# Start-up and tail of the two-layer hybrid-attention kernel: a second DMA issuing queue, a reordered split-product matmul loop, and a four-bank final output chunk

A Trainium2 kernel in Tile, reviewed for correctness before it was run.

## The reference

~~~python
import jax, jax.numpy as jnp
from jax import lax
import numpy as np
D_MODEL = 2048
BATCH = 1
SEQ = 256
DEPTH = 2
HEAD_DIM = 64
HALF_DIM = HEAD_DIM // 2
N_MIXERS = 4
N_HEADS_PER_MIXER = 8
MIX_WIDTH = N_MIXERS * N_HEADS_PER_MIXER * HEAD_DIM
IN_COLS = 4 * MIX_WIDTH + N_HEADS_PER_MIXER
N_QK_NORMED = 3
ROPE_THETA = 10000.0
RMS_EPS = 1e-6
Q_BLOCK = 128
DILATED_SEGMENTS = ((128, 1), (512, 4), (2048, 16))
MOBA_BLOCK = 256
MOBA_TOPK = 3
MOBA_Q_CHUNK = 64
NEG = -1e30
SCALE = HEAD_DIM ** -0.5
kernel_name = "hybrid_parallel_heads_dilated_stickbreak_moba_fox"
def rms_norm(x, g):
    xf = x.astype(jnp.float32)
    y = xf * lax.rsqrt(jnp.mean(xf * xf, axis=-1, keepdims=True) + RMS_EPS)
    return y * g.astype(jnp.float32)
def head_rms_norm(t, g):
    return t * lax.rsqrt(jnp.mean(t * t, axis=-1, keepdims=True) + RMS_EPS) * g.astype(jnp.float32)
def rope_tables(seq):
    inv = 1.0 / (ROPE_THETA ** (jnp.arange(0, HEAD_DIM, 2, dtype=jnp.float32) / HEAD_DIM))
    ang = jnp.arange(seq, dtype=jnp.float32)[:, None] * inv[None, :]
    return jnp.cos(ang), jnp.sin(ang)
def apply_rope(t, cos, sin):
    t1, t2 = t[..., :HALF_DIM], t[..., HALF_DIM:]
    return jnp.concatenate([t1 * cos - t2 * sin, t2 * cos + t1 * sin], axis=-1)
def banded_attention(q, k, v, span):
    L = q.shape[-2]
    lead = q.shape[:-2]
    nb = -(-L // Q_BLOCK)
    Lp = nb * Q_BLOCK
    pad = [(0, 0)] * len(lead) + [(0, Lp - L), (0, 0)]
    q, k, v = (jnp.pad(t, pad) for t in (q, k, v))
    qb = q.reshape(*lead, nb, Q_BLOCK, HEAD_DIM)
    kb = k.reshape(*lead, nb, Q_BLOCK, HEAD_DIM)
    vb = v.reshape(*lead, nb, Q_BLOCK, HEAD_DIM)
    zero = jnp.zeros_like(kb[..., :1, :, :])
    kwin = jnp.concatenate([jnp.concatenate([zero, kb[..., :-1, :, :]], axis=-3), kb], axis=-2)
    vwin = jnp.concatenate([jnp.concatenate([zero, vb[..., :-1, :, :]], axis=-3), vb], axis=-2)
    s = jnp.einsum('...nqd,...nkd->...nqk', qb, kwin) * SCALE
    blk = jnp.arange(nb)[:, None]
    qpos = blk * Q_BLOCK + jnp.arange(Q_BLOCK)[None, :]
    kpos = (blk - 1) * Q_BLOCK + jnp.arange(2 * Q_BLOCK)[None, :]
    dist = qpos[:, :, None] - kpos[:, None, :]
    mask = (dist >= 0) & (dist <= span) & (kpos[:, None, :] >= 0)
    s = jnp.where(mask, s, NEG)
    lse = jax.nn.logsumexp(s, axis=-1)
    p = jnp.exp(s - lse[..., None])
    o = jnp.einsum('...nqk,...nkd->...nqd', p, vwin)
    return o.reshape(*lead, Lp, HEAD_DIM)[..., :L, :], lse.reshape(*lead, Lp)[..., :L]
def dilated_attention(q, k, v):
    bsz, nh, seq, hd = q.shape
    outs, lses = [], []
    for window, dil in DILATED_SEGMENTS:
        L = seq // dil
        sub = lambda t: t.reshape(bsz, nh, L, dil, hd).swapaxes(2, 3)
        o, lse = banded_attention(sub(q), sub(k), sub(v), window // dil)
        outs.append(o.swapaxes(2, 3).reshape(bsz, nh, seq, hd))
        lses.append(lse.swapaxes(2, 3).reshape(bsz, nh, seq))
    w = jax.nn.softmax(jnp.stack(lses, axis=0), axis=0)
    return sum(w[i][..., None] * outs[i] for i in range(len(outs)))
def stick_breaking_attention(q, k, v):
    bsz, nh, seq, hd = q.shape
    kpos = jnp.arange(seq)
    def block(i):
        qi = lax.dynamic_slice_in_dim(q, i * Q_BLOCK, Q_BLOCK, axis=2)
        z = jnp.einsum('bhqd,bhkd->bhqk', qi, k) * SCALE
        qpos = i * Q_BLOCK + jnp.arange(Q_BLOCK)
        causal = kpos[None, :] < qpos[:, None]
        log_1mb = jnp.where(causal, jax.nn.log_sigmoid(-z), 0.0)
        after = lax.cumsum(log_1mb, axis=3, reverse=True) - log_1mb
        log_a = jnp.where(causal, jax.nn.log_sigmoid(z) + after, NEG)
        return jnp.einsum('bhqk,bhkd->bhqd', jnp.exp(log_a), v)
    out = lax.map(block, jnp.arange(seq // Q_BLOCK))
    return out.transpose(1, 2, 0, 3, 4).reshape(bsz, nh, seq, hd)
def moba_attention(q, k, v):
    bsz, nh, seq, hd = q.shape
    nblk = -(-seq // MOBA_BLOCK)
    sp = nblk * MOBA_BLOCK
    pad = [(0, 0), (0, 0), (0, sp - seq), (0, 0)]
    kb = jnp.pad(k, pad).reshape(bsz, nh, nblk, MOBA_BLOCK, hd)
    vb = jnp.pad(v, pad).reshape(bsz, nh, nblk, MOBA_BLOCK, hd)
    kmean = jnp.mean(kb, axis=3)
    topk = min(MOBA_TOPK, nblk)
    b_idx = jnp.arange(bsz)[:, None, None, None]
    h_idx = jnp.arange(nh)[None, :, None, None]
    blk_ids = jnp.arange(nblk)
    def chunk(i):
        start = i * MOBA_Q_CHUNK
        qi = lax.dynamic_slice_in_dim(q, start, MOBA_Q_CHUNK, axis=2)
        qpos = start + jnp.arange(MOBA_Q_CHUNK)
        qblk = qpos // MOBA_BLOCK
        gate = jnp.einsum('bhqd,bhnd->bhqn', qi, kmean)
        gate = jnp.where(blk_ids[None, :] < qblk[:, None], gate, NEG)
        _, sel = lax.top_k(gate, topk)
        valid = sel < qblk[None, None, :, None]
        ks = kb[b_idx, h_idx, sel]
        vs = vb[b_idx, h_idx, sel]
        s_sel = jnp.einsum('bhqd,bhqnkd->bhqnk', qi, ks) * SCALE
        s_sel = jnp.where(valid[..., None], s_sel, NEG).reshape(bsz, nh, MOBA_Q_CHUNK, topk * MOBA_BLOCK)
        own = start // MOBA_BLOCK
        k_own = lax.dynamic_index_in_dim(kb, own, axis=2, keepdims=False)
        v_own = lax.dynamic_index_in_dim(vb, own, axis=2, keepdims=False)
        s_own = jnp.einsum('bhqd,bhkd->bhqk', qi, k_own) * SCALE
        own_pos = own * MOBA_BLOCK + jnp.arange(MOBA_BLOCK)
        s_own = jnp.where(own_pos[None, :] <= qpos[:, None], s_own, NEG)
        p = jax.nn.softmax(jnp.concatenate([s_sel, s_own], axis=-1), axis=-1)
        p_sel = p[..., :topk * MOBA_BLOCK].reshape(bsz, nh, MOBA_Q_CHUNK, topk, MOBA_BLOCK)
        p_own = p[..., topk * MOBA_BLOCK:]
        return (jnp.einsum('bhqnk,bhqnkd->bhqd', p_sel, vs)
                + jnp.einsum('bhqk,bhkd->bhqd', p_own, v_own))
    out = lax.map(chunk, jnp.arange(seq // MOBA_Q_CHUNK))
    return out.transpose(1, 2, 0, 3, 4).reshape(bsz, nh, seq, hd)
def forgetting_attention(q, k, v, log_f):
    bsz, nh, seq, hd = q.shape
    cum = lax.cumsum(log_f, axis=2)
    kpos = jnp.arange(seq)
    def block(i):
        qi = lax.dynamic_slice_in_dim(q, i * Q_BLOCK, Q_BLOCK, axis=2)
        fi = lax.dynamic_slice_in_dim(cum, i * Q_BLOCK, Q_BLOCK, axis=2)
        s = jnp.einsum('bhqd,bhkd->bhqk', qi, k) * SCALE + fi[..., :, None] - cum[..., None, :]
        qpos = i * Q_BLOCK + jnp.arange(Q_BLOCK)
        s = jnp.where(kpos[None, :] <= qpos[:, None], s, NEG)
        return jnp.einsum('bhqk,bhkd->bhqd', jax.nn.softmax(s, axis=-1), v)
    out = lax.map(block, jnp.arange(seq // Q_BLOCK))
    return out.transpose(1, 2, 0, 3, 4).reshape(bsz, nh, seq, hd)
def setup_inputs(seed: int = 0) -> dict:
    key = jax.random.key(seed)
    ks = jax.random.split(key, 7)
    x = jax.random.normal(ks[0], (BATCH, SEQ, D_MODEL), jnp.float32)
    norm_gain = 1.0 + 0.02 * jax.random.normal(ks[1], (DEPTH, D_MODEL), jnp.float32)
    w_in = jax.random.normal(ks[2], (DEPTH, D_MODEL, IN_COLS), jnp.float32) * D_MODEL ** -0.5
    q_norm_gain = 1.0 + 0.02 * jax.random.normal(ks[3], (DEPTH, N_QK_NORMED, HEAD_DIM), jnp.float32)
    k_norm_gain = 1.0 + 0.02 * jax.random.normal(ks[4], (DEPTH, N_QK_NORMED, HEAD_DIM), jnp.float32)
    forget_bias = jax.random.uniform(ks[5], (DEPTH, N_HEADS_PER_MIXER), jnp.float32, 1.0, 5.0)
    w_out = jax.random.normal(ks[6], (DEPTH, MIX_WIDTH, D_MODEL), jnp.float32) * MIX_WIDTH ** -0.5
    return {"x": x, "norm_gain": norm_gain, "w_in": w_in, "q_norm_gain": q_norm_gain,
            "k_norm_gain": k_norm_gain, "forget_bias": forget_bias, "w_out": w_out}
def reference(x, norm_gain, w_in, q_norm_gain, k_norm_gain, forget_bias, w_out):
    bsz, seq, _ = x.shape
    cos, sin = rope_tables(seq)
    for layer in range(DEPTH):
        h = rms_norm(x, norm_gain[layer])
        proj = jnp.einsum('bsd,dc->bsc', h, w_in[layer].astype(jnp.float32))
        qkv = proj[..., :3 * MIX_WIDTH].reshape(bsz, seq, 3, N_MIXERS, N_HEADS_PER_MIXER, HEAD_DIM)
        qkv = qkv.transpose(2, 3, 0, 4, 1, 5)
        q, k, v = qkv[0], qkv[1], qkv[2]
        gate = proj[..., 3 * MIX_WIDTH:4 * MIX_WIDTH]
        log_f = jax.nn.log_sigmoid(proj[..., 4 * MIX_WIDTH:]
                                   + forget_bias[layer].astype(jnp.float32)).transpose(0, 2, 1)
        qn, kn = q_norm_gain[layer], k_norm_gain[layer]
        o_a = dilated_attention(apply_rope(head_rms_norm(q[0], qn[0]), cos, sin),
                                apply_rope(head_rms_norm(k[0], kn[0]), cos, sin), v[0])
        o_b = stick_breaking_attention(q[1], k[1], v[1])
        o_c = moba_attention(apply_rope(head_rms_norm(q[2], qn[1]), cos, sin),
                             apply_rope(head_rms_norm(k[2], kn[1]), cos, sin), v[2])
        o_d = forgetting_attention(head_rms_norm(q[3], qn[2]), head_rms_norm(k[3], kn[2]), v[3], log_f)
        y = jnp.stack([o_a, o_b, o_c, o_d], axis=1)
        y = y.transpose(0, 3, 1, 2, 4).reshape(bsz, seq, MIX_WIDTH)
        y = y * jax.nn.silu(gate)
        x = x + jnp.einsum('bsc,cd->bsd', y, w_out[layer].astype(jnp.float32)).astype(x.dtype)
    return x
_drawn_inputs = setup_inputs
def setup_inputs(seed=0):
    import zlib
    import numpy as np
    out = dict(_drawn_inputs(seed))
    spreads = {}
    factors = {'norm_gain': 5.144, 'q_norm_gain': 8.0, 'k_norm_gain': 8.0}
    for name, (base, spread) in spreads.items():
        noise = np.random.default_rng([zlib.crc32(name.encode()), seed]).standard_normal(out[name].shape)
        drawn = base * np.exp(spread * noise) if base else spread * noise
        out[name] = __import__('jax').numpy.asarray(drawn.astype(out[name].dtype))
    for name, factor in factors.items():
        out[name] = (out[name] * factor).astype(out[name].dtype)
    return out
~~~

## The kernel before

This version passed the check below.

~~~python
import math
from contextlib import ExitStack
import numpy as np
import concourse.bass as bass
import concourse.tile as tile
from concourse import mybir
from concourse._compat import with_exitstack
from concourse.masks import make_identity
F32 = mybir.dt.float32
F32R = mybir.dt.float32r
AF = mybir.ActivationFunctionType
OP = mybir.AluOpType
AX = mybir.AxisListType
P = 128
D_MODEL = 2048
SEQ = 256
DEPTH = 2
HD = 64
NH = 8
MIXW = 2048
KT = D_MODEL // P
CW = 512
NT = SEQ // P
EPS = 1e-6
SCALE = HD ** -0.5
NEG = -1e30
A, B, C, D = range(4)
IN_ORDER = [
    ("q", A, None), ("v", A, None), ("k", A, None),
    ("q", C, None), ("v", C, None), ("k", C, None),
    ("q", D, 0), ("g", A, None), ("q", D, 1), ("g", C, None), ("v", D, None), ("k", D, None),
    ("q", B, None), ("k", B, None), ("v", B, None),
    ("g", D, None), ("g", B, None),
]
HC = CW // 2
HW = HC + NH // 2
KIND = {"q": 0, "k": 1, "v": 2, "g": 3}
OUT_MIX = [A, C, D, B]
NORM_IDX = {A: 0, C: 1, D: 2}
N_MASK = 384 + 256 + 384
def halved(c):
    return c < len(IN_ORDER) and IN_ORDER[c][2] is not None
def units_of_layer():
    units = []
    two = [(0, 1), (2, 3)]
    for c in range(len(IN_ORDER)):
        for s in range(4):
            units += [(c, s, h) for h in ([(0, 1, 2, 3)] if halved(c) else two)]
    o = len(IN_ORDER)
    for c in (0, 1):
        for s in range(3):
            units += [(o + c, s, h) for h in two]
    for c in (0, 1):
        units += [(o + c, 3, h) for h in two]
    for c in (2, 3):
        for s in range(4):
            units += [(o + c, s, h) for h in two]
    return units
LAT = 3.0
class Plan:
    def __init__(self):
        self.clock = {}
        self.ready = {}
        self.last = {}
        self.table = None
    def now(self):
        return self.clock.get("T", 0.0)
    def run(self, eng, cost, outs, ins):
        start = self.clock.get(eng, 0.0)
        for t in ins:
            start = max(start, self.ready.get(t, 0.0))
        for t in outs:
            start = max(start, self.last.get(t, 0.0))
        end = start + cost
        self.clock[eng] = end
        for t in outs:
            self.ready[t] = max(self.ready.get(t, 0.0), end + (LAT if eng == "Q" else 0.13))
        for t in (*outs, *ins):
            self.last[t] = max(self.last.get(t, 0.0), end)
def _tile_of(a):
    t = getattr(a, "tensor", None)
    return None if t is None else t.name
class Engine:
    def __init__(self, plan, eng, name):
        self.plan, self.eng, self.name = plan, eng, name
    def __getattr__(self, op):
        f = getattr(self.eng, op)
        def call(*args, **kw):
            if op == "activation":
                self.switch(args[2])
            r = f(*args, **kw)
            aps = [a for a in (*args, *kw.values()) if _tile_of(a)]
            outs = [kw[k] for k in ("out", "accum_out") if k in kw]
            if "out" not in kw and args and _tile_of(args[0]):
                outs.insert(0, args[0])
            if not outs:
                return r
            names = {_tile_of(o) for o in outs}
            ins = {_tile_of(a) for a in aps} - names
            if any(a is not o and _tile_of(a) in names for a in aps for o in outs):
                ins |= names
            self.plan.run(self.name, self.cost(op, outs[0], aps, args, kw), names, ins)
            return r
        return call
    def switch(self, func):
        want = {AF.Sigmoid: "sigmoid_and_others", AF.Exp: "natural_log_exp_and_others",
                AF.Ln: "natural_log_exp_and_others"}.get(func, self.plan.table)
        if want != self.plan.table:
            self.plan.table = want
            self.eng.preload_act_table_set(want)
            self.plan.clock["S"] = self.plan.clock.get("S", 0.0) + 1.3
    def cost(self, op, out, aps, args, kw):
        n = out.free_size()
        if self.name == "Q":
            return max(0.45, n * 4 * out.shape[0] / 360e3)
        if self.name == "T":
            four = aps[-1].dtype == F32
            if op == "transpose":
                return 0.109
            if "lhsT" in kw and HD in (kw["lhsT"].shape[0], kw["lhsT"].shape[-1]):
                four = four / 2
            return 0.0034 + n * 0.0004477 if not four else n * 0.00169 * four
        if self.name == "S":
            return (0.19 if "accum_out" in kw else 0.1) + n * 0.00083
        if self.name == "G":
            return 0.05 + n * 0.0023
        if op == "reduce_sum":
            n = max(a.free_size() for a in aps)
        return 0.07 + n * (0.00052 if op in ("tensor_scalar_mul", "tensor_scalar") else 0.00104)
@with_exitstack
def hybrid_kernel(ctx, tc, x_tr, w_all, w_half, gain, qk_gain, f_bias, rope, masks, out):
    nc = tc.nc
    plan = Plan()
    V, S, G, T, Q = (Engine(plan, e, n) for e, n in ((nc.vector, "V"), (nc.scalar, "S"), (nc.gpsimd, "G"),
                                                    (nc.tensor, "T"), (nc.sync, "Q")))
    const = ctx.enter_context(tc.tile_pool(name="const", bufs=1))
    big = ctx.enter_context(tc.tile_pool(name="big", bufs=1))
    lay = ctx.enter_context(tc.tile_pool(name="lay", bufs=1))
    work = ctx.enter_context(tc.tile_pool(name="work", bufs=1))
    sm_p = ctx.enter_context(tc.tile_pool(name="sm", bufs=4))
    ATT, WB, WARM = 4, 3, 4
    proj = ctx.enter_context(tc.tile_pool(name="proj", bufs=1, space=bass.MemoryType.PSUM))
    att = ctx.enter_context(tc.tile_pool(name="att", bufs=1, space=bass.MemoryType.PSUM))
    dram = ctx.enter_context(tc.tile_pool(name="dram", bufs=1, space=bass.MemoryType.DRAM))
    ctx.enter_context(tc.manual_schedule())
    slots = dict(q=2, k=2, v=2, tmp=5, gs=4, qt=2, nb=1, p=2, be=1, pt=2, o=2, wh=WB, wl=WB, raw=3)
    rings = {t: (work, [None] * n) for t, n in slots.items()}
    rings["att"] = (att, [None] * ATT)
    rings["proj"] = (proj, [None] * 4)
    LU = units_of_layer()
    UNITS = [(l, *u) for l in range(DEPTH) for u in LU]
    NU = len(UNITS)
    ROWS, ROW_OF = [], []
    for l, c, s, h in UNITS:
        if h[0] == 0:
            ROWS.append((l, c, s))
        ROW_OF.append(len(ROWS) - 1)
    raw, wh, wl = {}, {}, {}
    def load_raw(i):
        if i >= len(ROWS):
            return
        l, c, s = ROWS[i]
        t = new("raw", (P, 4, HW if halved(c) else CW), f"raw{i}")
        if halved(c):
            Q.dma_start(t, w_half[l, IN_ORDER[c][2], s])
            raw[i] = t
            return
        c -= sum(halved(k) for k in range(c))
        if i == 0:
            for h in range(4):
                Q.dma_start(t[:, h, :], w_all[l, c, s, :, h, :])
                if h < 2:
                    Q.dma_start(xt[0][:, h, :], x_tr[0, :, h, :])
                if h == 0:
                    Q.dma_start(gain_sb, gain)
        elif i < 3:
            for h in range(2):
                Q.dma_start(t[:, 2 * h:2 * h + 2, :], w_all[l, c, s, :, 2 * h:2 * h + 2, :])
                Q.dma_start(xt[2 * i + h], x_tr[2 * i + h])
        else:
            Q.dma_start(t, w_all[l, c, s])
        raw[i] = t
    def split(u):
        if u >= NU:
            return
        _, c, _, h = UNITS[u]
        r = raw[ROW_OF[u]]
        w = HW if halved(c) else CW
        a = new("wh", (P, len(h), w), f"wh{u}", F32R)
        b = new("wl", (P, len(h), w), f"wl{u}", F32R)
        if u == 0:
            for j in range(2):
                S.activation(a[:, j, :], r[:, j, :], AF.Copy)
                split_x(j, 0)
                V.tensor_sub(b[:, j, :], r[:, j, :], a[:, j, :])
        else:
            S.activation(a, r[:, h[0]:h[-1] + 1, :], AF.Copy)
            V.tensor_sub(b, r[:, h[0]:h[-1] + 1, :], a)
        wh[u], wl[u] = a, b
        if h[-1] == 3:
            done(raw.pop(ROW_OF[u]))
    ident = const.tile([P, P], F32, name="ident")
    ones = const.tile([P, SEQ], F32, name="ones")
    rope_sb = const.tile([P, 2, NT, HD], F32, name="rope_sb")
    mask_sb = const.tile([P, N_MASK], F32, name="mask_sb")
    gain_sb = const.tile([P, DEPTH, KT], F32, name="gain_sb")
    fb_sb = const.tile([NH, DEPTH], F32, name="fb_sb")
    xt = [big.tile([P, 2, SEQ], F32, name=f"xt{k}") for k in range(KT // 2)]
    xh, xl = ([big.tile([P, SEQ], F32R, name=f"x{n}{k}") for k in range(KT)] for n in "hl")
    yh, yl = ([big.tile([P, 2, SEQ], F32R, name=f"y{n}{k}") for k in range(KT // 2)] for n in "hl")
    dil_m = mask_sb[:, 0:384]
    cau_m = mask_sb[:, 384:640]
    str_m = mask_sb[:, 640:1024]
    flags = set()
    def split_x(kt, l):
        src = xt[kt // 2][:, kt % 2, :]
        g = gain_sb[:, l, kt:kt + 1]
        S.activation(xh[kt], src, AF.Copy, scale=g)
        V.scalar_tensor_tensor(xl[kt], src, g, xh[kt], op0=OP.mult, op1=OP.subtract)
        flags.add((l, "x", kt))
    def rsqrt_of(y, v, a):
        S.activation(a, v, AF.Ln)
        S.activation(y, a, AF.Exp, scale=-0.5)
        V.scalar_tensor_tensor(a, y, -0.5, v, op0=OP.mult, op1=OP.mult)
        V.tensor_mul(a, a, y)
        V.scalar_tensor_tensor(y, a, 1.5, y, op0=OP.add, op1=OP.mult)
    tasks = []
    PAIRS = 2
    res = {"pairs": 0}
    TOL = 0.3
    BEHIND = (2.0, 3.0)
    behind = [0.0]
    def spawn(g, first=False):
        at = sum(t[2] for t in tasks) if first else len(tasks)
        tasks.insert(at, [g, None, first])
    def run_tasks():
        moved = False
        for t in list(tasks):
            behind[0] = BEHIND[t[2]]
            while t[1] is None or t[1]():
                moved = True
                try:
                    t[1] = next(t[0])
                except StopIteration:
                    tasks.remove(t)
                    break
        return moved
    def advance():
        if not run_tasks():
            plan.clock["T"] = plan.now() + 0.2
            assert plan.now() < 5000, [t[0].__name__ for t in tasks]
    def coming(names, tol):
        return all(plan.ready.get(n, 0.0) <= plan.now() + tol for n in names)
    def pe(*aps, **need):
        names = [_tile_of(a) for a in aps]
        return lambda: coming(names, 0.0) and room(0.0, **need)
    def vs(*aps, **need):
        names = [_tile_of(a) for a in aps]
        return lambda: (coming(names, TOL) and room(TOL, **need)
                        and all(plan.clock.get(e, 0.0) <= plan.now() + behind[0] for e in "VS"))
    def new(tag, shape, name, dtype=F32):
        pool, slots = rings[tag]
        free = [i for i, t in enumerate(slots) if t is None or t in left]
        i = min(free, key=lambda i: plan.last.get(slots[i], 0.0))
        t = pool.tile(list(shape), dtype, tag=f"{tag}{i}", name=name, bufs=1)
        plan.last[_tile_of(t)] = plan.last.get(slots[i], 0.0)
        slots[i] = _tile_of(t)
        return t
    def done(*ts):
        left.update(_tile_of(t) for t in ts)
    def room(tol, **need):
        now = plan.now() + tol
        return all(sum(t is None or t in left and plan.last.get(t, 0.0) <= now for t in rings[tag][1]) >= n
                   for tag, n in need.items())
    left = set()
    def bank(name, shape=(P, CW)):
        return new("att", shape, name)
    rr = {}
    def add_square(k, l):
        if k == 0:
            rr["acc"] = lay.tile([P, 2, SEQ], F32, tag="acc", name=f"acc{l}")
            S.activation(rr["acc"], xt[k], AF.Square)
            return
        sq = new("tmp", (P, 2, SEQ), f"xsq{l}{k}")
        S.activation(sq, xt[k], AF.Square)
        V.tensor_add(rr["acc"], rr["acc"], sq)
        done(sq)
    def token_scale(l):
        acc = rr["acc"]
        a = new("tmp", (P, SEQ), f"xss{l}")
        V.tensor_add(a, acc[:, 0, :], acc[:, 1, :])
        yield pe(a, att=1)
        ps = bank(f"rb_ps{l}")
        T.matmul(ps[:, 0:SEQ], lhsT=ones[:, 0:P], rhs=a, start=True, stop=True)
        yield vs(ps, tmp=2)
        v = new("tmp", (P, SEQ), f"rv{l}")
        V.tensor_scalar(v, ps[:, 0:SEQ], 1.0 / D_MODEL, EPS, op0=OP.mult, op1=OP.add)
        done(ps)
        rb = lay.tile([P, SEQ], F32, tag="rb", name=f"rb{l}", bufs=2)
        rsqrt_of(rb, v, a)
        done(v, a)
        dg = new("tmp", (P, NT, P), f"dg{l}")
        r = lay.tile([P, 2, NT], F32, tag="r", name=f"r{l}", bufs=2)
        V.tensor_mul(dg, rb.rearrange("p (t q) -> p t q", t=NT), ident.unsqueeze(1).to_broadcast([P, NT, P]))
        V.reduce_sum(r[:, 0, :], dg, axis=AX.X)
        done(dg)
        V.tensor_mul(r[:, 1, :], r[:, 0, :], r[:, 0, :])
        rr[l] = (r, rb)
    def first_scale():
        for k in range(KT // 2):
            yield vs(xt[k], tmp=1)
            add_square(k, 0)
        yield vs(rr["acc"], tmp=1)
        yield from token_scale(0)
    tabs = {}
    def rope_tables(l):
        yield vs(tmp=1)
        gk = new("tmp", (P, 2, 2, 2, HD), f"qkg{l}")
        gd = lay.tile([P, 2, HD], F32, tag="gd", name=f"gd{l}")
        Q.dma_start(gk, qk_gain[l, :, 0:2])
        Q.dma_start(gd, qk_gain[l, :, 2, :, 0])
        yield vs(gk)
        tb = lay.tile([P, 2, 2, 2, NT, HD], F32, tag="tabs", name=f"tabs{l}", bufs=1)
        for n in range(2):
            for j in range(2):
                for a in range(2):
                    g = gk[:, n, j, a, :].unsqueeze(1).to_broadcast([P, NT, HD])
                    G.tensor_mul(tb[:, n, j, a], rope_sb[:, a], g)
        done(gk)
        tabs[l] = (gd, tb)
    st = {}
    def get(l, m):
        return st.setdefault((l, m), {})
    def evac_qk(l, m, j, half, ps):
        s = get(l, m)
        h0, nh = (0, NH) if half is None else (half * NH // 2, NH // 2)
        hs = slice(h0, h0 + nh)
        nm = f"{'qk'[j]}{l}{m}{h0}"
        if m == B:
            yield lambda: l in rr
            rb = rr[l][1]
            yield vs(rb, *ps, **{"qk"[j]: 1})
            x = new("qk"[j], (P, 4, SEQ), nm)
            for b in range(2):
                V.tensor_mul(x[:, 2 * b:2 * b + 2, :], ps[b].rearrange("p (i t) -> p i t", i=2),
                             rb.unsqueeze(1).to_broadcast([P, 2, SEQ]))
            done(*ps)
            s["qk"[j]] = x
            return
        if half == 0:
            s["f"] = lay.tile([P, NT, NH], F32, tag="fl", name=f"fl{l}")
        ss = sm_p.tile([P, NT, nh], F32, tag="ss", name=f"ss{nm}")
        heads = [a[:, 0:nh * HD].rearrange("p (h d) -> p h d", h=nh) for a in ps]
        for t in range(NT):
            yield vs(ps[t], tmp=1)
            sq = new("tmp", (P, nh, HD), f"sq{nm}{t}")
            S.activation(sq, heads[t], AF.Square)
            V.reduce_sum(ss[:, t, :], sq, axis=AX.X)
            done(sq)
        yield lambda: l in rr
        r = rr[l][0]
        yield vs(ss, r)
        r2 = r[:, 1, :].unsqueeze(2).to_broadcast([P, NT, nh])
        r1 = r[:, 0, :].unsqueeze(2).to_broadcast([P, NT, nh])
        v = sm_p.tile([P, NT, nh], F32, tag="vv", name=f"vv{nm}")
        V.tensor_mul(v, ss, r2)
        V.tensor_scalar(v, v, 1.0 / HD, EPS, op0=OP.mult, op1=OP.add)
        f = sm_p.tile([P, NT, nh], F32, tag="ff", name=f"ff{nm}")
        rsqrt_of(f, v, sm_p.tile([P, NT, nh], F32, tag="fa", name=f"fa{nm}"))
        V.tensor_mul(f, f, r1)
        if half is not None:
            for t in range(NT):
                V.tensor_scalar_mul(s["f"][:, t, hs], ps[t][:, HC:HW], r[:, 0, t:t + 1])
            if half == 1:
                spawn(forget(l), True)
        yield vs(f)
        yield lambda: l in tabs
        gd, tb = tabs[l]
        n = NORM_IDX[m]
        if h0 == 0:
            yield vs(**{"qk"[j]: 1})
            x = new("qk"[j], (P, NT, NH, HD), nm)
            s["x" + "qk"[j]] = x
        else:
            yield lambda: "x" + "qk"[j] in s
            x = s["x" + "qk"[j]]
        for t in range(NT):
            V.tensor_mul(x[:, t, hs], heads[t], f[:, t, :].unsqueeze(2).to_broadcast([P, nh, HD]))
        done(*ps)
        for t in range(NT):
            z = x[:, t, hs]
            yield vs(x, tmp=0 if m == D else 1)
            if m == D:
                V.tensor_mul(z, z, gd[:, j, :].unsqueeze(1).to_broadcast([P, nh, HD]))
            else:
                mm = new("tmp", (P, NH, HD), f"m{nm}{t}")
                V.tensor_mul(mm.rearrange("p h (a d) -> p h a d", a=2),
                             z.rearrange("p h (a d) -> p h a d", a=2)[:, :, ::-1, :],
                             tb[:, n, j, 1, t].rearrange("p (a d) -> p a d", a=2).unsqueeze(1)
                             .to_broadcast([P, NH, 2, HD // 2]))
                V.tensor_mul(z, z, tb[:, n, j, 0, t].unsqueeze(1).to_broadcast([P, NH, HD]))
                V.tensor_add(z, z, mm)
                done(mm)
        if h0 + nh < NH:
            return
        s["qk"[j]] = x.rearrange("p t h d -> p t (h d)")
    def evac_v(l, m, ps):
        yield lambda: l in rr
        yield vs(*ps, v=1)
        s = get(l, m)
        x = new("v", (P, NT, CW), f"v{l}{m}")
        for t in range(NT):
            S.activation(x[:, t, :], ps[t], AF.Copy, scale=rr[l][0][:, 0, t:t + 1])
        done(*ps)
        s["v"] = x
    def evac_g(l, m, ps):
        s = get(l, m)
        yield lambda: l in rr
        rb = rr[l][1]
        yield vs(rb, *ps, gs=2)
        gs = []
        for b in range(2):
            g = new("gs", (P, 2, SEQ), f"gs{l}{m}{b}")
            V.tensor_mul(g, ps[b].rearrange("p (j t) -> p j t", j=2), rb.unsqueeze(1).to_broadcast([P, 2, SEQ]))
            gs.append(g)
        done(*ps)
        yield vs(*gs, tmp=2)
        sg = []
        for b in range(2):
            t = new("tmp", (P, 2, SEQ), f"sg{l}{m}{b}")
            S.activation(t, gs[b], AF.Sigmoid)
            sg.append(t)
        for b in range(2):
            V.tensor_mul(gs[b], gs[b], sg[b])
        done(*sg)
        yield lambda: (l, m, "o") in flags
        o = s["o"]
        for b in range(2):
            yield vs(gs[b], o)
            sl = 2 * m + b
            V.tensor_mul(gs[b], gs[b], o[:, 2 * b:2 * b + 2, :])
            S.activation(yh[sl], gs[b], AF.Copy)
            V.tensor_sub(yl[sl], gs[b], yh[sl])
            flags.update((l, "y", k) for k in range(4 * m + 2 * b, 4 * m + 2 * b + 2))
            done(gs[b])
        done(o)
    def forget(l):
        f = get(l, D)["f"]
        yield pe(f, att=1)
        ps = bank(f"f_ps{l}")
        for t in range(NT):
            T.transpose(ps[0:NH, t * P:(t + 1) * P], f[:, t, :], ident)
        yield vs(ps, tmp=2)
        u = new("tmp", (NH, SEQ), f"fu{l}")
        e = new("tmp", (NH, SEQ), f"fe{l}")
        V.tensor_scalar(u, ps[0:NH, 0:SEQ], fb_sb[:, l:l + 1], None, op0=OP.add)
        done(ps)
        S.activation(e, u, AF.Abs)
        S.activation(e, e, AF.Exp, scale=-1.0)
        S.activation(e, e, AF.Ln, bias=1.0)
        yield vs(e)
        V.tensor_scalar_min(u, u, 0.0)
        V.tensor_sub(u, u, e)
        V.tensor_tensor_scan(e, ones[0:NH, :], u, 0.0, op0=OP.mult, op1=OP.add)
        V.tensor_scalar_mul(u, e, -1.0 / SCALE)
        rows = dram.tile([NH, SEQ], F32, name=f"rows{l}")
        Q.dma_start(rows, u)
        done(u)
        done(e)
        yield pe(rows)
        rr[l, "cum"] = rows
    def pair(l, m, hp):
        s = get(l, m)
        nm = f"{l}{m}{hp}"
        own = [slice(0, HD), slice(HD, P)]
        if m == D:
            yield pe(s["q"], s["k"], att=1, p=1, nb=1)
            p = new("p", (P, 2, 388), f"p{nm}")
            rows = rr[l, "cum"]
            nb = new("nb", (P, 2, SEQ), f"nb{nm}")
            Q.dma_start(nb, rows[2 * hp:2 * hp + 2, :].unsqueeze(0).to_broadcast([P, 2, SEQ]))
        if m == B:
            qt, kt = s["q"][:, hp, :], s["k"][:, hp, :]
        else:
            if m != D:
                yield pe(s["q"], s["k"], att=1)
            ps = bank(f"t{nm}")
            for j in range(2):
                for t in range(NT):
                    c = slice(j * SEQ + t * P, j * SEQ + (t + 1) * P)
                    T.transpose(ps[:, c], s["qk"[j]][:, t, hp * P:(hp + 1) * P], ident)
            if hp == 3:
                done(s["q"], s["k"])
            yield vs(ps, qt=1)
            h = new("qt", (P, 2 * SEQ), f"qt{nm}")
            S.activation(h, ps, AF.Copy)
            done(ps)
            qt, kt = h[:, 0:SEQ], h[:, SEQ:]
        if m == D:
            yield vs(nb)
            for a, b in ((0, 128), (128, 384)):
                V.tensor_add(p[:, :, a:b], nb[:, :, 0:b - a],
                             cau_m[:, 256 - (b - a):256].unsqueeze(1).to_broadcast([P, 2, b - a]))
            done(nb)
            yield pe(qt, att=2)
        else:
            yield pe(qt, kt, att=2, p=1)
            p = new("p", (P, 2, 388), f"p{nm}")
        b0, b1 = bk = [bank(f"s{nm}{i}") for i in range(2)]
        sc = [[b[:, 0:P], b[:, P:P + SEQ]] for b in bk]
        for t in range(NT):
            n = (t + 1) * P
            for i in range(2):
                T.matmul(sc[i][t], lhsT=qt[own[i], t * P:n], rhs=kt[own[i], 0:n], start=t == 0, stop=True,
                         skip_group_check=True)
        if m != B:
            done(h)
        elif hp == 3:
            done(s["q"], s["k"])
        yield vs(b0, b1)
        if m == B:
            for i in range(2):
                V.tensor_add(p[:, i, 0:384], bk[i][:, 0:384], str_m)
            done(b0, b1)
            yield vs(p, be=1)
            be = new("be", (P, 2, 388), f"be{nm}")
            S.activation(be[:, :, 0:384], p[:, :, 0:384], AF.Sigmoid, scale=SCALE)
            S.activation(p[:, :, 0:384], p[:, :, 0:384], AF.Sigmoid, scale=-SCALE)
            yield vs(p, be)
            for i in range(2):
                for a, b in ((0, 128), (128, 384)):
                    r = p[:, i, a:b][:, ::-1]
                    V.tensor_tensor_scan(r, r, ones[:, 0:b - a], 1.0, op0=OP.mult, op1=OP.min)
            V.memset(p[:, :, 384:385], 1.0)
            V.tensor_mul(p[:, :, 0:384], be[:, :, 0:384], p[:, :, 1:385])
            done(be)
        else:
            mx = sm_p.tile([P, 4], F32, tag="mx", name=f"mx{nm}")
            de = sm_p.tile([P, 4], F32, tag="de", name=f"de{nm}")
            for i in range(2):
                for t, (a, b) in enumerate(((0, 128), (128, 384))):
                    mk = dil_m[:, a:b] if m == A else p[:, i, a:b] if m == D else cau_m[:, 256 - (b - a):256]
                    V.tensor_tensor_reduce(out=p[:, i, a:b], in0=sc[i][t], in1=mk, op0=OP.add, op1=OP.max,
                                           scale=1.0, scalar=-3e38, accum_out=mx[:, 2 * i + t:2 * i + t + 1])
            V.tensor_scalar_mul(mx, mx, -SCALE)
            done(b0, b1)
            yield vs(mx)
            for i in range(2):
                for t, (a, b) in enumerate(((0, 128), (128, 384))):
                    c = slice(2 * i + t, 2 * i + t + 1)
                    S.activation(p[:, i, a:b], p[:, i, a:b], AF.Exp, bias=mx[:, c], scale=SCALE, accum_out=de[:, c])
            yield vs(de)
            V.reciprocal(de, de)
            for i in range(2):
                for t, (a, b) in enumerate(((0, 128), (128, 384))):
                    V.tensor_scalar_mul(p[:, i, a:b], p[:, i, a:b], de[:, 2 * i + t:2 * i + t + 1])
        yield pe(p, att=2)
        pt_ps = [bank(f"pt{nm}{i}") for i in range(2)]
        for i in range(2):
            for c in range(3):
                T.transpose(pt_ps[i][:, c * P:(c + 1) * P], p[:, i, c * P:(c + 1) * P], ident)
        done(p)
        yield vs(*pt_ps, pt=1)
        pt = new("pt", (P, 2, 384), f"ptb{nm}")
        S.activation(pt[:, 0, :], pt_ps[0][:, 0:384], AF.Copy)
        V.tensor_copy(pt[:, 1, :], pt_ps[1][:, 0:384])
        done(*pt_ps)
        yield pe(pt, s["v"], att=1)
        ops = bank(f"o{nm}")
        v = s["v"]
        for kb in range(2):
            for i in range(2):
                vh = v[:, kb, (2 * hp + i) * HD:(2 * hp + i + 1) * HD]
                T.matmul(ops[i * HD:(i + 1) * HD, kb * P:SEQ], lhsT=vh,
                         rhs=pt[:, i, 0:256] if kb == 0 else pt[:, i, 256:384], start=(kb == 0), stop=(kb == 1))
        done(pt)
        if hp == 3:
            done(v)
        yield vs(ops, o=1 if hp == 0 else 0)
        if hp == 0:
            s["o"] = new("o", (P, 4, SEQ), f"o{l}{m}")
        S.activation(s["o"][:, hp, :], ops[:, 0:SEQ], AF.Copy)
        done(ops)
        res["pairs"] -= 1
        if hp == 3:
            flags.add((l, m, "o"))
    def attention(l, m):
        yield lambda: all(k in get(l, m) for k in "qkv") and (m != D or (l, "cum") in rr)
        for hp in range(4):
            yield lambda: res["pairs"] < PAIRS
            res["pairs"] += 1
            spawn(pair(l, m, hp))
    def out_chunk(l, c, ps):
        yield vs(*ps)
        for b in range(2):
            k = 2 * c + b
            if l < DEPTH - 1:
                V.tensor_add(xt[k], xt[k], ps[b].rearrange("p (i t) -> p i t", i=2))
                continue
            for i in range(2):
                V.tensor_add(xt[k][:, i, :], xt[k][:, i, :], ps[b][:, i * SEQ:(i + 1) * SEQ])
                if c == 3:
                    Q.dma_start(out[k, :, i, :], xt[k][:, i, :])
            if c < 3:
                Q.dma_start(out[k], xt[k])
        done(*ps)
        if l == DEPTH - 1:
            return
        for b in range(2):
            k = 2 * c + b
            yield vs(xt[k], tmp=1)
            split_x(2 * k, l + 1)
            split_x(2 * k + 1, l + 1)
            add_square(k, l + 1)
        if c == 3:
            yield vs(rr["acc"], tmp=1)
            yield from token_scale(l + 1)
    banks = {}
    def unit(u):
        l, c, s, h = UNITS[u]
        a, b = wh.pop(u), wl.pop(u)
        out_c = c >= len(IN_ORDER)
        key = (l, c)
        if key not in banks:
            while not room(1e9, proj=2):
                advance()
            banks[key] = [new("proj", (P, CW), f"pj{l}_{c}_{i}") for i in range(2)]
        ps = banks[key]
        steps = []
        for j, kt in enumerate(h):
            if j % 2 == 0 or not halved(c):
                run_tasks()
            first = s == 0 and kt == 0
            last = s == 3 and kt == 3
            if out_c:
                k = 4 * OUT_MIX[s] + kt
                hi, lo = yh[k // 2][:, k % 2, :], yl[k // 2][:, k % 2, :]
            else:
                k = 4 * s + kt
                hi, lo = xh[k], xl[k]
            while (l, "y" if out_c else "x", k) not in flags:
                advance()
            if out_c or IN_ORDER[c][0] == "g" or IN_ORDER[c][1] == B and IN_ORDER[c][0] != "v":
                if u == NU - 1:
                    steps.append((a, b, j, hi, lo))
                    continue
                for cb in range(4):
                    o = ps[cb // 2][:, (cb % 2) * SEQ:(cb % 2 + 1) * SEQ]
                    w = slice(cb * P, (cb + 1) * P)
                    T.matmul(o, lhsT=a[:, j, w], rhs=hi, start=first and cb % 2 == 0, stop=False,
                             skip_group_check=True)
                    T.matmul(o, lhsT=a[:, j, w], rhs=lo, start=False, stop=False, skip_group_check=True)
                    T.matmul(o, lhsT=b[:, j, w], rhs=hi, start=False, stop=last and cb % 2 == 1,
                             skip_group_check=True)
            else:
                for t in range(NT):
                    ts = slice(t * P, (t + 1) * P)
                    o = ps[t][:, 0:HW] if halved(c) else ps[t]
                    T.matmul(o, lhsT=hi[:, ts], rhs=a[:, j, :], start=first, stop=False)
                    T.matmul(o, lhsT=hi[:, ts], rhs=b[:, j, :], start=False, stop=False)
                    T.matmul(o, lhsT=lo[:, ts], rhs=a[:, j, :], start=False, stop=last)
        for cb in range(4 if steps else 0):
            o = ps[cb // 2][:, (cb % 2) * SEQ:(cb % 2 + 1) * SEQ]
            w = slice(cb * P, (cb + 1) * P)
            for a, b, j, hi, lo in steps:
                T.matmul(o, lhsT=a[:, j, w], rhs=hi, start=False, stop=False, skip_group_check=True)
                T.matmul(o, lhsT=a[:, j, w], rhs=lo, start=False, stop=False, skip_group_check=True)
                T.matmul(o, lhsT=b[:, j, w], rhs=hi, start=False, stop=cb % 2 == 1 and j == 1, skip_group_check=True)
        done(a, b)
        if s == 3 and h[-1] == 3:
            ps = banks.pop(key)
            if out_c:
                spawn(out_chunk(l, c - len(IN_ORDER), ps), True)
                return
            kind, m, half = IN_ORDER[c]
            if kind in "qk":
                spawn(evac_qk(l, m, KIND[kind], half, ps), True)
            elif kind == "v":
                spawn(evac_v(l, m, ps), True)
                spawn(attention(l, m))
            else:
                spawn(evac_g(l, m, ps), True)
    G.memset(ones, 1.0)
    warm = bank("warm")
    for _ in range(WARM):
        T.matmul(warm[:, 0:SEQ], lhsT=ones[:, 0:P], rhs=ones, start=True, stop=True)
    done(warm)
    make_identity(nc, ident)
    S.switch(AF.Exp)
    load_raw(0)
    Q.dma_start(xt[1], x_tr[1])
    load_raw(1)
    split(0)
    split(1)
    split_x(2, 0)
    split_x(3, 0)
    LA_RAW = 2
    LA_SPLIT = 2
    sched = {}
    for u in range(NU):
        l, c, s, h = UNITS[u]
        lu = u % len(LU)
        if h[0] == 0:
            load_raw(ROW_OF[u] + LA_RAW)
        if u in (1, 2):
            Q.dma_start(xt[u + 5], x_tr[u + 5])
        if u == 4:
            Q.dma_start(rope_sb, rope)
        if u == 6:
            Q.dma_start(fb_sb, f_bias)
        if u == 8:
            Q.dma_start(mask_sb, masks)
        if u + LA_SPLIT < NU:
            split(u + LA_SPLIT)
        if u < 6:
            split_x(2 * (u + 2), 0)
            split_x(2 * (u + 2) + 1, 0)
        if u == 4:
            spawn(first_scale())
        if lu == 8:
            spawn(rope_tables(l), True)
        unit(u)
    while tasks:
        advance()
def _rope_tables():
    inv = (1.0 / (np.float32(10000.0) ** (np.arange(0, HD, 2, dtype=np.float32) / np.float32(HD)))).astype(np.float32)
    ang = np.arange(SEQ, dtype=np.float32)[:, None] * inv[None, :]
    cos, sin = np.cos(ang).astype(np.float32), np.sin(ang).astype(np.float32)
    both = np.stack([np.concatenate([cos, cos], 1), np.concatenate([-sin, sin], 1)])
    return np.ascontiguousarray(both.reshape(2, NT, P, HD).transpose(2, 0, 1, 3))
def _masks():
    p = np.arange(P)
    rows = []
    def blocks(f):
        q0 = f(p[:, None], np.arange(P)[None, :])
        q1 = f(P + p[:, None], np.arange(SEQ)[None, :])
        return np.concatenate([q0, q1], 1)
    def dilated(q, k):
        d = q - k
        n = sum(((d >= 0) & (d % dil == 0) & (d // dil <= w // dil)).astype(np.float64)
                for w, dil in ((128, 1), (512, 4), (2048, 16)))
        return np.where(n > 0, np.log(np.maximum(n, 1.0)) / SCALE, NEG)
    rows.append(blocks(dilated))
    rows.append(np.where(P + p[:, None] >= np.arange(SEQ)[None, :], 0.0, NEG))
    rows.append(blocks(lambda q, k: np.where(k < q, 0.0, NEG)))
    return np.ascontiguousarray(np.concatenate(rows, 1).astype(np.float32))
def _layout(x, norm_gain, w_in, q_norm_gain, k_norm_gain, forget_bias, w_out):
    x, norm_gain, w_in, q_norm_gain, k_norm_gain, forget_bias, w_out = (
        np.asarray(t) for t in (x, norm_gain, w_in, q_norm_gain, k_norm_gain, forget_bias, w_out))
    x2 = x.reshape(SEQ, D_MODEL)
    nin = sum(half is None for _, _, half in IN_ORDER)
    w_all = np.empty((DEPTH, nin + 4, 4, P, 4, CW), np.float32)
    w_half = np.empty((DEPTH, 2, 4, P, 4, HW), np.float32)
    for l in range(DEPTH):
        c = 0
        for kind, m, half in IN_ORDER:
            col = KIND[kind] * MIXW + m * NH * HD
            if half is None:
                w_all[l, c] = w_in[l, :, col:col + CW].reshape(4, 4, P, CW).transpose(0, 2, 1, 3)
                c += 1
                continue
            for w, at, n in ((slice(0, HC), col + half * HC, HC), (slice(HC, HW), 4 * MIXW + half * (HW - HC), HW - HC)):
                w_half[l, half, ..., w] = w_in[l, :, at:at + n].reshape(4, 4, P, n).transpose(0, 2, 1, 3)
        for c in range(4):
            w = w_out[l, :, c * CW:(c + 1) * CW].reshape(4, 4, P, CW).transpose(0, 2, 1, 3)
            w_all[l, nin + c] = w[OUT_MIX]
    g = np.stack([q_norm_gain, k_norm_gain], 2)
    g = np.stack([g, np.concatenate([g[..., HD // 2:], g[..., :HD // 2]], -1)], 3)
    return {
        "x_tr": np.ascontiguousarray(x2.T.reshape(KT // 2, 2, P, SEQ).transpose(0, 2, 1, 3)),
        "w_all": w_all,
        "w_half": w_half,
        "gain": np.ascontiguousarray(norm_gain.reshape(DEPTH, KT, P).transpose(2, 0, 1)),
        "qk_gain": np.ascontiguousarray(np.broadcast_to(g[:, None], (DEPTH, P, 3, 2, 2, HD))),
        "f_bias": np.ascontiguousarray(forget_bias.T),
        "rope": _rope_tables(),
        "masks": _masks(),
    }
def kernel(**inputs):
    import concourse.bacc as _bacc
    from concourse.bass_utils import run_bass_kernel_spmd as _run
    nc = _bacc.Bacc("TRN2", target_bir_lowering=False, num_devices=1, dynamic_dma_scratch_size=1024)
    arrays, args = {}, []
    for name, a in _layout(**inputs).items():
        arrays[f"in_{name}_dram"] = a
        args.append(nc.dram_tensor(f"in_{name}_dram", a.shape, mybir.dt.from_np(a.dtype), kind="ExternalInput").ap())
    args.append(nc.dram_tensor("out_0_dram", (KT // 2, P, 2, SEQ), F32, kind="ExternalOutput").ap())
    with tile.TileContext(nc) as tc:
        hybrid_kernel(tc, *args)
    r = _run(nc, [arrays], core_ids=[0])
    return np.ascontiguousarray(r.results[0]["out_0_dram"].transpose(3, 0, 2, 1)).reshape(1, SEQ, D_MODEL)
~~~

## The change

The change shortens both ends of the kernel. At the start, the first x halves and the gain are issued from the scalar queue beside the weight loads, and the first two units run, within each k tile, the high-by-high products before the products that need the low parts. At the end, the last output chunk spreads its four column blocks over four PSUM banks, two borrowed from the idle attention ring. Each block can then be added to the residual and stored as soon as its own matmuls finish, with the stores alternating between two queues.

~~~diff
--- before.py
+++ after.py
@@ -132,8 +132,9 @@
     nc = tc.nc
     plan = Plan()
     V, S, G, T, Q = (Engine(plan, e, n) for e, n in ((nc.vector, "V"), (nc.scalar, "S"), (nc.gpsimd, "G"),
                                                     (nc.tensor, "T"), (nc.sync, "Q")))
+    Q2 = Engine(plan, nc.scalar, "Q")
     const = ctx.enter_context(tc.tile_pool(name="const", bufs=1))
     big = ctx.enter_context(tc.tile_pool(name="big", bufs=1))
     lay = ctx.enter_context(tc.tile_pool(name="lay", bufs=1))
     work = ctx.enter_context(tc.tile_pool(name="work", bufs=1))
@@ -169,11 +170,11 @@
         if i == 0:
             for h in range(4):
                 Q.dma_start(t[:, h, :], w_all[l, c, s, :, h, :])
                 if h < 2:
-                    Q.dma_start(xt[0][:, h, :], x_tr[0, :, h, :])
+                    Q2.dma_start(xt[0][:, h, :], x_tr[0, :, h, :])
                 if h == 0:
-                    Q.dma_start(gain_sb, gain)
+                    Q2.dma_start(gain_sb, gain)
         elif i < 3:
             for h in range(2):
                 Q.dma_start(t[:, 2 * h:2 * h + 2, :], w_all[l, c, s, :, 2 * h:2 * h + 2, :])
                 Q.dma_start(xt[2 * i + h], x_tr[2 * i + h])
@@ -589,21 +590,28 @@
         for hp in range(4):
             yield lambda: res["pairs"] < PAIRS
             res["pairs"] += 1
             spawn(pair(l, m, hp))
+    def out_last(ps):
+        for cb in range(4):
+            yield vs(ps[cb])
+            x = xt[6 + cb // 2][:, cb % 2, :]
+            V.tensor_add(x, x, ps[cb][:, 0:SEQ])
+            (Q, Q2)[cb % 2].dma_start(out[6 + cb // 2, :, cb % 2, :], x)
+            done(ps[cb])
     def out_chunk(l, c, ps):
+        if len(ps) == 4:
+            yield from out_last(ps)
+            return
         yield vs(*ps)
         for b in range(2):
             k = 2 * c + b
             if l < DEPTH - 1:
                 V.tensor_add(xt[k], xt[k], ps[b].rearrange("p (i t) -> p i t", i=2))
                 continue
             for i in range(2):
                 V.tensor_add(xt[k][:, i, :], xt[k][:, i, :], ps[b][:, i * SEQ:(i + 1) * SEQ])
-                if c == 3:
-                    Q.dma_start(out[k, :, i, :], xt[k][:, i, :])
-            if c < 3:
-                Q.dma_start(out[k], xt[k])
+            Q.dma_start(out[k], xt[k])
         done(*ps)
         if l == DEPTH - 1:
             return
         for b in range(2):
@@ -615,8 +623,12 @@
         if c == 3:
             yield vs(rr["acc"], tmp=1)
             yield from token_scale(l + 1)
     banks = {}
+    def place(ps, cb):
+        if len(ps) == 4:
+            return ps[cb][:, 0:SEQ], True, True
+        return ps[cb // 2][:, (cb % 2) * SEQ:(cb % 2 + 1) * SEQ], cb % 2 == 0, cb % 2 == 1
     def unit(u):
         l, c, s, h = UNITS[u]
         a, b = wh.pop(u), wl.pop(u)
         out_c = c >= len(IN_ORDER)
@@ -624,8 +636,11 @@
         if key not in banks:
             while not room(1e9, proj=2):
                 advance()
             banks[key] = [new("proj", (P, CW), f"pj{l}_{c}_{i}") for i in range(2)]
+            if (l, c) == UNITS[-1][:2]:
+                banks[key][1:1] = [bank("pjl0")]
+                banks[key] += [bank("pjl1")]
         ps = banks[key]
         steps = []
         for j, kt in enumerate(h):
             if j % 2 == 0 or not halved(c):
@@ -644,29 +659,29 @@
                 if u == NU - 1:
                     steps.append((a, b, j, hi, lo))
                     continue
                 for cb in range(4):
-                    o = ps[cb // 2][:, (cb % 2) * SEQ:(cb % 2 + 1) * SEQ]
+                    o, new_bank, ends = place(ps, cb)
                     w = slice(cb * P, (cb + 1) * P)
-                    T.matmul(o, lhsT=a[:, j, w], rhs=hi, start=first and cb % 2 == 0, stop=False,
-                             skip_group_check=True)
+                    T.matmul(o, lhsT=a[:, j, w], rhs=hi, start=first and new_bank, stop=False, skip_group_check=True)
                     T.matmul(o, lhsT=a[:, j, w], rhs=lo, start=False, stop=False, skip_group_check=True)
-                    T.matmul(o, lhsT=b[:, j, w], rhs=hi, start=False, stop=last and cb % 2 == 1,
-                             skip_group_check=True)
+                    T.matmul(o, lhsT=b[:, j, w], rhs=hi, start=False, stop=last and ends, skip_group_check=True)
             else:
-                for t in range(NT):
-                    ts = slice(t * P, (t + 1) * P)
-                    o = ps[t][:, 0:HW] if halved(c) else ps[t]
-                    T.matmul(o, lhsT=hi[:, ts], rhs=a[:, j, :], start=first, stop=False)
-                    T.matmul(o, lhsT=hi[:, ts], rhs=b[:, j, :], start=False, stop=False)
-                    T.matmul(o, lhsT=lo[:, ts], rhs=a[:, j, :], start=False, stop=last)
+                three = [(hi, a), (lo, a), (hi, b)]
+                todo = [(t, n) for t in range(NT) for n in range(3)]
+                if u < 2:
+                    todo.sort(key=lambda x: x[1])
+                for t, n in todo:
+                    x, w = three[n]
+                    T.matmul(ps[t][:, 0:HW] if halved(c) else ps[t], lhsT=x[:, t * P:(t + 1) * P], rhs=w[:, j, :],
+                             start=first and n == 0, stop=last and n == 2)
         for cb in range(4 if steps else 0):
-            o = ps[cb // 2][:, (cb % 2) * SEQ:(cb % 2 + 1) * SEQ]
+            o, _, ends = place(ps, cb)
             w = slice(cb * P, (cb + 1) * P)
             for a, b, j, hi, lo in steps:
                 T.matmul(o, lhsT=a[:, j, w], rhs=hi, start=False, stop=False, skip_group_check=True)
                 T.matmul(o, lhsT=a[:, j, w], rhs=lo, start=False, stop=False, skip_group_check=True)
-                T.matmul(o, lhsT=b[:, j, w], rhs=hi, start=False, stop=cb % 2 == 1 and j == 1, skip_group_check=True)
+                T.matmul(o, lhsT=b[:, j, w], rhs=hi, start=False, stop=ends and j == 1, skip_group_check=True)
         done(a, b)
         if s == 3 and h[-1] == 3:
             ps = banks.pop(key)
             if out_c:
@@ -685,10 +700,10 @@
     for _ in range(WARM):
         T.matmul(warm[:, 0:SEQ], lhsT=ones[:, 0:P], rhs=ones, start=True, stop=True)
     done(warm)
     make_identity(nc, ident)
+    load_raw(0)
     S.switch(AF.Exp)
-    load_raw(0)
     Q.dma_start(xt[1], x_tr[1])
     load_raw(1)
     split(0)
     split(1)
~~~

## The check

The check is the build for the chip, then a run in the instruction-level simulator with its race detector on. The run must end, and the outputs must be finite and agree with the reference within bounds. The ways it can end:

A. it passes
B. a data race: two accesses to the same memory (SBUF, PSUM or DRAM) that nothing orders, a PSUM bank conflict among them
C. a semaphore race: a wait that different increments can meet, or an increment or clear that is not ordered with a wait and can change what the wait sees
D. deadlock or hang: instructions wait on each other for ever, whether the build finds the cycle, the simulator stops, or the run times out
E. NaN or inf turns up in an output or on the way
F. wrong values: finite, but they differ from the reference by more than the check allows
G. a read of memory that was never written or still holds another tile's data, or an access out of bounds
H. the build refuses the kernel: no space, an operand or instruction that the hardware rules do not allow, or a check of the builder such as low-precision accumulation
I. the chip stops the program with an error

## The review, before the run

**PSUM for the last chunk (most new code).** `banks[key][1:1] = [bank("pjl0")]` followed by `banks[key] += [bank("pjl1")]` gives `[proj, att, proj, att]`, four entries. `bank` calls `new("att", ...)` with no `room` test, so an empty free list would raise in `min`.
- Before layer 1 reaches this chunk, the `s=3` units of the three earlier output chunks have waited on `(l, "y", k)` for mixer B. Those flags follow `(l, m, "o")`, which the last pair sets after `done(ops)`.
- `forget` and `token_scale(1)` ended before that, and layer 1 runs no further `token_scale`.
- All four att slots are therefore free and two are taken. The total stays 4 + 4 = 8 banks.
- Tile orders the first matmul into each att slot behind the old tile's last reader. Every access to the old tile comes earlier in program order, so no cycle forms.

**Accumulation flags.** `place` returns `(ps[cb][:, 0:SEQ], True, True)` for four banks.
- `start=first and new_bank` fires once per bank, at `s=0, kt=0`.
- The deferred last unit closes each bank with `stop=ends and j == 1`.
- The Trainium skill's PSUM page says a starting matmul clears the written-bits of its whole bank. With one group per bank, nothing else is disturbed.
- With two banks, `place` reproduces the old `cb % 2 == 0` and `cb % 2 == 1` rules.
- Columns 256–511 are never written in these four tiles, and `out_last` reads only `[:, 0:SEQ]`.

**Bank collision.** VectorE may read block 0 while TensorE writes block 1. These are now different banks, and each add depends on the last matmul into its own tile.

**Output indices.** The old code used `k = 2*c + b` with `c=3` and half `i`. The new code uses `6 + cb//2` and `cb % 2`. With `cb = 2b + i` these agree for both `xt` and `out`. Chunks 0–2 of layer 1 still store `out[k]` once, after both adds.

**Stores on two queues.** Queue Q reads `xt[6][:,0,:]` while VectorE writes `xt[6][:,1,:]`. The bytes are disjoint, and the old code had the same overlap. The DRAM destinations `out[k,:,0,:]` and `out[k,:,1,:]` are disjoint 1 KiB runs. Each store waits on its own add, and no ACT work follows that a blocked scalar queue could hold up.

**Loads on two queues.** `xt[0]` and `gain_sb` are const/big tiles that are written once here. The consumers in `split_x` come later in program order, so Tile gives them waits on the scalar-issued DMAs. The skill's DMA page says separate issuing engines give no ordering, so everything rests on completion semaphores. Tile generates these, including where a semaphore lane passes from one issuing engine to the other. This is the place that deserves the least trust, because the previous version issued from SP only. It is still ordinary use of the framework.

**Table preload.** `load_raw(0)` now precedes `S.switch(AF.Exp)`. It needs nothing from the table and does not touch `plan.table`. The first activation still follows the preload.

**Matmul reorder.** `three = [(hi, a), (lo, a), (hi, b)]` is the same set of products.
- `start` needs `n == 0` and `stop` needs `n == 2`, which are first and last per `t` in both orders.
- For `u < 2` the stable sort interleaves `t=0` and `t=1`. They live in different banks and were already open together across `kt`.
- `todo`, `x`, `w` and `n` clash with nothing used later, and `a`, `b` stay bound for `done`.
- Only fp32 summation order changes, so the numerical effect is at rounding level.

**Planner.** `Q2` is named "Q", so its costs go on the same clock. Timing shifts are small, and the tasks' allocations and the proj banks remain guarded by `room`. `yield from out_last(ps)` passes predicates through, and `done` is called on all four banks. With program-order dependencies only, no engine can wait on later work.

Chances: A 92, B 2, C 2, D 1, E 0.5, F 1, G 0.5, H 1, I 0.
Forecast: A

## The result

The version passed the check. It also gave the right result on a Trainium2 chip.

## Which parts matter

Each of these was run through the same check:

- the change without its part at lines 173 to 594 (from `Q.dma_start(xt[0][:, h, :], x_tr[0, :, h, :])`) of the kernel before: read memory that it had not written, or went out of bounds ("RuntimeError: Attempt to read data for psum tensor pj1_20_0_9830 (id: 272) accessed memory that's potentially conflicting with /   - pj1_18_0_9292 (line 266, id: 268)")
- the change without its part at lines 668 to 690 (from `T.matmul(o, lhsT=b[:, j, w], rhs=hi, start=False, stop=cb % 2 == 1 and`) of the kernel before: passed the check

## Why

**The riskiest place is the half-filled banks of the last chunk.** For `(l, c) == UNITS[-1][:2]` the list becomes four tiles, `pj1_20_0`, `pjl0`, `pj1_20_1` and `pjl1`. Here `17 + 3 = 20` is the last output chunk. `place` returns `ps[cb][:, 0:SEQ], True, True`, so each 512-column tile receives columns 0–255 only. The upper half still holds whatever the slot's previous tile left there.

What keeps this right is the matching read: `V.tensor_add(x, x, ps[cb][:, 0:SEQ])`, reached through `if len(ps) == 4:` in `out_chunk`.

**One run decides this.** The part from line 173 to 594 holds the two scalar-queue loads, `out_last` and, by the line count, the dispatch to it. Without that part the check stopped with "Attempt to read data for psum tensor pj1_20_0_9830 (id: 272) accessed memory that's potentially conflicting with", naming `pj1_18_0_9292`.

That fits the old body of `out_chunk`, which reads `ps[b][:, i * SEQ:(i + 1) * SEQ]`. For `b = 0` and `i = 1` this is columns 256–511 of `pj1_20_0`, which nothing wrote. `pj1_18_0` is the first tile of output chunk 1. Each chunk takes two of four proj slots, so chunk 20 reusing a slot of chunk 18 is what the ring predicts. Producer, dispatch and consumer must therefore change together.

**Start flags.** With one block per bank, `start=first and new_bank` fires once in every bank. If the rule had stayed at `cb % 2 == 0`, the two borrowed attention banks would never have been started. By the Trainium skill's PSUM page, their matmuls would then add to old data wherever the written-bits were set. That variant was not run.

**Stop flags and preload order.** The second run put back `stop=cb % 2 == 1 and j == 1`, which leaves blocks 0 and 2 with no stop, and put `load_raw(0)` back behind `S.switch(AF.Exp)`. It passed. Neither edit carries the result. This agrees with the PSUM page, where the last-matmul flag has no observable effect.

**Slots.** `bank("pjl0")` and `bank("pjl1")` are taken without a `room` test. An empty free list would make `min` in `new` raise during the build. The build went through, so two slots were free.

**Reordered products.** For each `t`, `n == 0` still comes first and `n == 2` last. `start` and `stop` therefore stay at the ends of each group, also after the sort for `u < 2`, where the two groups lie in different banks. The three products are the same, and only the rounding order moves.

**Two queues.** `Q2` loads `xt[0]` and `gain_sb` before `split_x` reads them, and Tile supplies the waits. The two halves of each output tile are disjoint in SBUF and in DRAM, and each store follows its own add. The race detector was on for the passing run.

**Not settled.** The loads through `Q2` were removed only together with `out_last`, so their own effect is not isolated. The new product order and the new start rule were never removed alone. No timing is shown.

## On a chip

The chip run gave the right result, so for this input the simulator's pass carried over. A simulator pass alone leaves open how a PSUM slip would show: the simulator refuses a read of another tile's bytes, while the skill's PSUM page says clearing touches only the written-bits and leaves old data readable, so the left-out variant might return wrong numbers there without an error (not run).

## The review in hindsight

The forecast was right. The deciding step was "Columns 256–511 are never written in these four tiles, and `out_last` reads only `[:, 0:SEQ]`". The first left-out run failed on a read of `pj1_20_0` that conflicts with an earlier tile, which is what the wide read would do.

One argument was looser than it reads. The review called all four attention slots "therefore free" because the flag follows "the last pair". The code sets `(l, m, "o")` when `hp == 3` finishes, and `PAIRS = 2` lets the pair before it still be open. Nothing in those lines forces that earlier pair to end first. At most one pair can still be open by then, and a pair holds at most two attention banks at a time, so the two slots needed are free either way. The build's success, where an empty list would raise, agrees.

The review also listed the closing `stop` among the accumulation rules without saying whether anything depends on it. The second run shows that this check does not for blocks 0 and 2, whose matmuls carry `skip_group_check=True`. Naming the scalar-queue loads as least trusted was cautious, and no run shown points at them.

## What to carry to other kernels

When a change spreads a result over more banks and fills each one only partly, check that every reader narrows its columns and is actually reached for the new layout; the unfilled columns still belong to the slot's earlier tile. Then check that each new bank gets its own starting matmul, since by the skill's PSUM page a matmul without that flag adds to old data wherever the written-bit is set. Where the matmuls carry `skip_group_check=True`, the last-matmul flag deserves less attention: a run here passed the simulator check with two output tiles never given one in such matmuls.
